# A change to a kernel

A Trainium2 kernel in Tile. Each change is traced through the code before it is run; then its result is given, and at the end why.

## The inputs

From the reference program:

~~~python
D_MODEL = 1024
BATCH = 1
SEQ = 256
DEPTH = 2
N_MIXERS = 3
D_HEAD = 64
ROT_DIM = D_HEAD // 4
ROPE_THETA = 500000.0
D_FF = 2816
PLE_DIM = 256
RMS_EPS = 1e-6
NEG_INF = -1e30
N_NORMS = 8
A_PAIRS = ((128, 1), (512, 4), (2048, 16))
A_HEADS = 8
A_BLOCK = 64
B_HEADS = 16
B_KV_HEADS = 4
B_RADIUS = 128
B_BLOCK = 128
C_HEADS = 16
GRID_W = 64
NA_ROWS = 8
NA_COLS = 16
NA_QC = 16
NA_KC = 2 * NA_QC
kernel_name = "hybrid_dilated_swa_natten_macaron"
_drawn_inputs = setup_inputs
def setup_inputs(seed: int = 0) -> dict:
    key = jax.random.key(seed)
    ks = jax.random.split(key, 16)
    f32 = jnp.float32
    def dense(k, shape, fan_in):
        return jax.random.normal(k, shape, f32) * (fan_in ** -0.5)
    n_a = len(range(0, DEPTH, N_MIXERS))
    n_b = len(range(1, DEPTH, N_MIXERS))
    n_c = len(range(2, DEPTH, N_MIXERS))
    ng = len(A_PAIRS)
    return {
        "x": jax.random.normal(ks[0], (BATCH, SEQ, D_MODEL), f32),
        "p": jax.random.normal(ks[1], (DEPTH, BATCH, SEQ, PLE_DIM), f32),
        "norm_g": 1.0 + 0.02 * jax.random.normal(ks[2], (DEPTH, N_NORMS, D_MODEL), f32),
        "ffn_wi": dense(ks[3], (DEPTH, 2, D_MODEL, 2 * D_FF), D_MODEL),
        "ffn_wo": dense(ks[4], (DEPTH, 2, D_FF, D_MODEL), D_FF),
        "ple_proj": dense(ks[5], (DEPTH, PLE_DIM, D_MODEL), PLE_DIM),
        "ple_gate": dense(ks[6], (DEPTH, D_MODEL, D_MODEL), D_MODEL),
        "a_wqkv": dense(ks[7], (n_a, D_MODEL, 3 * ng * A_HEADS * D_HEAD), D_MODEL),
        "a_wo": dense(ks[8], (n_a, A_HEADS * D_HEAD, D_MODEL), A_HEADS * D_HEAD),
        "b_wqkv": dense(ks[9], (n_b, D_MODEL, (B_HEADS + 2 * B_KV_HEADS) * D_HEAD), D_MODEL),
        "b_wo": dense(ks[10], (n_b, B_HEADS * D_HEAD, D_MODEL), B_HEADS * D_HEAD),
        "b_sink": 0.5 * jax.random.normal(ks[11], (n_b, B_HEADS), f32),
        "c_wqkv": dense(ks[12], (n_c, D_MODEL, 3 * C_HEADS * D_HEAD), D_MODEL),
        "c_wo": dense(ks[13], (n_c, C_HEADS * D_HEAD, D_MODEL), C_HEADS * D_HEAD),
        "c_rpb": 0.1 * jax.random.normal(ks[14], (n_c, C_HEADS, 2 * NA_ROWS - 1, 2 * NA_COLS - 1), f32),
    }
def setup_inputs(seed=0):
    import zlib
    import numpy as np
    out = dict(_drawn_inputs(seed))
    spreads = {}
    factors = {'b_sink': 8.0}
    for name, (base, spread) in spreads.items():
        noise = np.random.default_rng([zlib.crc32(name.encode()), seed]).standard_normal(out[name].shape)
        drawn = base * np.exp(spread * noise) if base else spread * noise
        out[name] = __import__('jax').numpy.asarray(drawn.astype(out[name].dtype))
    for name, factor in factors.items():
        out[name] = (out[name] * factor).astype(out[name].dtype)
    return out
~~~

## The kernel

This version passes the check below.

~~~python
from contextlib import ExitStack
import concourse.bass as bass
import concourse.tile as tile
from concourse import mybir
from concourse.masks import make_identity
from concourse._compat import with_exitstack
F32 = mybir.dt.float32
F32R = mybir.dt.float32r
I32 = mybir.dt.int32
AF = mybir.ActivationFunctionType
ALU = mybir.AluOpType
P = 128
D = 1024
KT = D // P
DFF = 2816
NJ = DFF // 256
DH = 64
EPS = 1e-6
LO = 512
RAWS = 5
SPLIT_A = False
M4 = 11
PREP = 6
E_AT = None
GATE_AT = 8
GATE_N = 4
FA = 5
FB = 5
AHEAD = 2
WARM = 9
PASSES = ((0, 0), (0, 1), (1, 0))
@with_exitstack
def trunk_kernel(ctx, tc, x, p, norm_g, ffn_wi, ffn_wo, ple_proj, ple_gate, a_wqkv, a_wo,
                 b_wqkv, b_wo, b_sink, rope, mask_a, mask_b, out):
    nc = tc.nc
    pool = lambda name, bufs, **kw: ctx.enter_context(tc.tile_pool(name=name, bufs=bufs, **kw))
    const = pool("const", 1)
    stat = pool("stat", 8)
    raws = pool("raws", RAWS)
    wts = pool("wts", 9)
    hgs = pool("hgs", 1)
    m4 = pool("m4", M4)
    w2 = pool("w2", 12)
    ps_y = pool("ps_y", 4, space=bass.MemoryType.PSUM)
    ps_a = pool("ps_a", 2, space=bass.MemoryType.PSUM)
    ps_t = pool("ps_t", 2, space=bass.MemoryType.PSUM)
    E = mybir.EngineType
    ident = const.tile([P, P], F32, name="ident")
    make_identity(nc, ident)
    h = [const.tile([P, D], F32, name=f"h{t}") for t in range(2)]
    def small():
        return stat.tile([P, 1], F32, name="small", tag="small", bufs=40)
    def w2_tile(shape, dt=F32):
        return w2.tile(shape, dt, name="w2t", tag="w2t")
    def m4_tile(shape, dt=F32):
        return m4.tile(shape, dt, name="m4t", tag="m4t")
    def bank(which, shape=(P, 512)):
        pl = {"y": ps_y, "a": ps_a, "t": ps_t}[which]
        return pl.tile(list(shape), F32, name=f"ps{which}", tag=f"ps{which}")
    def split(dst_hi, dst_lo, src):
        nc.scalar.copy(dst_hi, src)
        nc.vector.tensor_tensor(dst_lo, src, dst_hi.bitcast(F32), ALU.subtract)
    def weight(loads, later=False, big=False):
        raw = raws.tile([P, 1024], F32, name="raw", tag="raw")
        if big:
            w = [m4_tile([P, 1024], F32R) for _ in range(2)]
        else:
            pair = wts.tile([P, 2, 1024], F32R, name="w", tag="w")
            w = [pair[:, 0, :], pair[:, 1, :]]
        for dst, src in loads:
            nc.sync.dma_start(dst(raw), src)
        def cast(step):
            for i in range(0, 1024, step):
                nc.scalar.copy(w[0][:, i:i + step], raw[:, i:i + step])
            for i in range(0, 1024, LO):
                c = slice(i, i + LO)
                nc.vector.tensor_tensor(w[1][:, c], raw[:, c], w[0][:, c].bitcast(F32), ALU.subtract)
            return w
        if later:
            return lambda: cast(512)
        return cast(1024)
    def weight_kt2(src, c, cols, later=False):
        n = len(cols)
        wd = 512 // n
        v = src[c * 256:(c + 1) * 256, :].rearrange("(kt p) f -> p kt f", p=P)
        return weight([
            (lambda r, i=i: r.rearrange("p (kt f) -> p kt f", kt=2)[:, :, i * wd:(i + 1) * wd],
             v[:, :, c0:c0 + wd]) for i, c0 in enumerate(cols)], later)
    def weight_rows(src, k, big=False):
        return weight([(lambda r: r, src[k * P:(k + 1) * P, :])], big=big)
    def inv_rms(parts, factor):
        k = 256.0 / (3.0 * factor)
        accs = []
        for a in parts:
            junk = w2_tile([P, 512])
            s = small()
            nc.scalar.activation(junk, a, AF.Square, scale=k / 32.0, accum_out=s)
            accs.append(s)
        v, z0, t0, z1, t1, q, r = [small() for _ in range(7)]
        stt = nc.vector.scalar_tensor_tensor
        nc.vector.tensor_scalar(v, accs[0], accs[1], EPS * k * k, ALU.add, ALU.add)
        nc.vector.tensor_scalar(z0.bitcast(I32), v.bitcast(I32), -0.5, 1597463007.0 - 2.0 ** 31, ALU.mult, ALU.add)
        stt(t0, z0, z0, v, ALU.mult, ALU.mult)
        stt(z1, t0, -3.0, z0, ALU.add, ALU.mult)
        stt(t1, z1, z1, v, ALU.mult, ALU.mult)
        stt(q, t1, -40.0 / 3.0, t1, ALU.add, ALU.mult)
        stt(r, q, 80.0, z1, ALU.add, ALU.mult)
        return r
    def load_g(row):
        gb = const.tile([P, D], F32, name="gb", tag="gb", bufs=2)
        nc.sync.dma_start(gb, norm_g[row // 8, row % 8:row % 8 + 1, :].partition_broadcast(P))
        return gb
    class Act:
        def __init__(self, t, row):
            self.t, self.row, self.T, self._rstd = t, row, None, None
        def fin(self):
            if self.T is not None:
                return
            t = self.t
            self.T = hgs.tile([P, 2, D], F32R, name=f"hgT{t}", tag=f"hgT{t}")
            hgs_ = []
            for q in range(2):
                pt = bank("t")
                for k in range(4):
                    kk = 4 * q + k
                    nc.tensor.transpose(pt[:, k * P:(k + 1) * P], h[t][:, kk * P:(kk + 1) * P], ident)
                hg = w2_tile([P, 4, P])
                nc.vector.tensor_tensor(hg, pt.rearrange("p (k q) -> p k q", k=4),
                                        gcol[:, 4 * q:4 * q + 4, self.row].unsqueeze(2).broadcast_to([P, 4, P]), ALU.mult)
                hgs_.append(hg)
            for q, hg in enumerate(hgs_):
                qs = slice(q * 512, (q + 1) * 512)
                split(self.T[:, 0, qs], self.T[:, 1, qs], hg.rearrange("p k q -> p (k q)"))
        @property
        def rstd(self):
            if self._rstd is None:
                hh = h[self.t]
                self._rstd = inv_rms([hh[:, 0:512], hh[:, 512:1024]], 1.0)
            return self._rstd
    def boundary(t, y, gb, factor, row):
        yg = []
        for i in range(2):
            g = w2_tile([P, 512])
            nc.vector.tensor_tensor(g, y[i], gb[:, i * 512:(i + 1) * 512], ALU.mult)
            yg.append(g)
        r = inv_rms(y, factor)
        for i in range(2):
            s = slice(i * 512, (i + 1) * 512)
            nc.vector.scalar_tensor_tensor(h[t][:, s], yg[i], r, h[t][:, s], ALU.mult, ALU.add)
        if row is not None:
            return Act(t, row)
    def lhs(a, hl, k):
        return a.T[:, hl, k * P:(k + 1) * P]
    def nothing():
        pass
    def proj(ps, a, ws, mid=nothing, part=range(4), hi_first=False):
        a.fin()
        if hi_first:
            order = [(kk, n) for n in (0, 2, 1) for kk in range(8)]
            for i, (kk, n) in enumerate(order):
                xh, wh = PASSES[n]
                nc.tensor.matmul(ps, lhs(a, xh, kk), ws[kk // 2][wh][:, (kk % 2) * 512:(kk % 2 + 1) * 512],
                                 start=(i == 0), stop=(i == 23))
            return
        for c in part:
            for k in range(2):
                for n, (xh, wh) in enumerate(PASSES):
                    nc.tensor.matmul(ps, lhs(a, xh, 2 * c + k), ws[c][wh][:, k * 512:(k + 1) * 512],
                                     start=(c == 0 and k == 0 and n == 0), stop=(c == 3 and k == 1 and n == 2))
            if c == 1:
                mid()
    def rowprods(y, lhsf, ws, first=True, last=True, tail=2, after=None):
        n = len(ws)
        tail = min(tail, n) if last else 0
        def one(k, half):
            for i, (xh, wh) in enumerate(PASSES):
                nc.tensor.matmul(y[half], lhsf(k, xh), ws[k][wh][:, half * 512:(half + 1) * 512],
                                 start=(first and k == 0 and i == 0), stop=(last and k == n - 1 and i == 2))
        for k in range(n - tail):
            for half in range(2):
                one(k, half)
            if after:
                after(k)
        for half in range(2):
            for k in range(n - tail, n):
                one(k, half)
    def ffn(acts, wi, wo, g_row, row, nxt, first=None, hook=None):
        w1, w2s, sus, uT, y, fps = {}, {}, {}, {}, {}, {}
        if first:
            w1[0] = first[0]
        def f1(t, j, mid=nothing, part=range(4)):
            if j not in w1:
                w1[j] = [weight_kt2(wi, c, (j * 256, DFF + j * 256)) for c in range(4)]
            if 0 in part:
                fps[t] = bank("a")
            ps = fps[t]
            proj(ps, acts[t], w1[j], mid, part, first is not None and t == 0 and j == 0)
            if 3 not in part:
                return
            su = w2_tile([P, 2, 256])
            nc.scalar.activation(su[:, 0, :], ps[:, 0:256], AF.Silu, scale=acts[t].rstd)
            nc.vector.scalar_tensor_tensor(su[:, 1, :], ps[:, 256:512], acts[t].rstd, su[:, 0, :],
                                           ALU.mult, ALU.mult)
            sus[t, j] = su
        def tr(t, j):
            su = sus.pop((t, j))
            pt = bank("t")
            for f in range(2):
                nc.tensor.transpose(pt[:, f * P:(f + 1) * P], su[:, 1, f * P:(f + 1) * P], ident)
            u = w2_tile([P, 2, 256], F32R)
            split(u[:, 0, :], u[:, 1, :], pt[:, 0:256])
            uT[t, j] = u
        def f2(t, j):
            if j not in w2s:
                w2s[j] = [weight_rows(wo, 2 * j + f) for f in range(2)]
            if j == 0:
                y[t] = [bank("y") for _ in range(2)]
            u = uT.pop((t, j))
            rowprods(y[t], lambda f, hl: u[:, hl, f * P:(f + 1) * P], w2s[j], j == 0, j == NJ - 1)
        f1(0, 0)
        f1(0, 1, acts[1].fin)
        if first:
            first[1].close()
        tr(0, 0)
        f1(1, 0)
        tr(0, 1)
        f2(0, 0)
        f1(1, 1)
        tr(1, 0)
        f2(1, 0)
        for j in range(2, NJ - 1):
            f1(0, j)
            tr(1, j - 1)
            f1(1, j)
            tr(0, j)
            f2(0, j - 1)
            f2(1, j - 1)
            if hook:
                hook(j)
            if j == 2:
                gb = load_g(g_row)
                if first:
                    load_tokens([rp[:, t, :] for t in range(2)], rope)
        j = NJ - 1
        f1(0, j)
        tr(1, j - 1)
        f2(0, j - 1)
        tr(0, j)
        f1(1, j, part=(0, 1))
        f2(0, j)
        a0 = boundary(0, y[0], gb, 0.5, row)
        f1(1, j, part=(2, 3))
        f2(1, j - 1)
        nxt()
        tr(1, j)
        a0.fin()
        f2(1, j)
        a1 = boundary(1, y[1], gb, 0.5, row)
        return [a0, a1]
    rp = const.tile([P, 2, 32], F32, name="rp")
    def rope_(q, t, nh):
        v = q.rearrange("p (h d) -> p h d", d=DH)
        rt = w2_tile([P, 2, 8, 16])
        cc = rp[:, t, 0:16].unsqueeze(1).broadcast_to([P, nh, 16])
        sn = rp[:, t, 16:24].unsqueeze(1).broadcast_to([P, nh, 8])
        sp = rp[:, t, 24:32].unsqueeze(1).broadcast_to([P, nh, 8])
        a, b = rt[:, 0, 0:nh, :], rt[:, 1, 0:nh, :]
        nc.vector.tensor_tensor(b[:, :, 0:8], v[:, :, 8:16], sn, ALU.mult)
        nc.vector.tensor_tensor(b[:, :, 8:16], v[:, :, 0:8], sp, ALU.mult)
        nc.vector.tensor_tensor(a, v[:, :, 0:16], cc, ALU.mult)
        nc.vector.tensor_tensor(v[:, :, 0:16], a, b, ALU.add)
    def neg_scaled(a):
        r = small()
        nc.vector.tensor_scalar(r, a.rstd, -0.125, None, ALU.mult)
        return r
    def heads_T(src, dst, t, n):
        pt = bank("t")
        for i in range(n):
            nc.tensor.transpose(pt[:, i * P:(i + 1) * P], src[:, i * P:(i + 1) * P], ident)
        v = pt[:, 0:n * P].rearrange("p (n q) -> p n q", n=n)
        if len(dst) == 1:
            nc.scalar.copy(dst[0][:, :, t * P:(t + 1) * P], v)
        else:
            split(dst[0][:, :, t * P:(t + 1) * P], dst[1][:, :, t * P:(t + 1) * P], v)
    def score_mm(out, q, k, rows, qi, ki, qs, ks):
        if len(q) == 1:
            nc.tensor.matmul(out, q[0][rows, qi, qs], k[0][rows, ki, ks], start=True, stop=True)
        else:
            for n, (a, b) in enumerate(PASSES):
                nc.tensor.matmul(out, q[a][rows, qi, qs], k[b][rows, ki, ks], start=(n == 0), stop=(n == 2))
    def pv_out(o_ps, oT, slot):
        split(oT[:, 0, slot, :], oT[:, 1, slot, :], o_ps[:, 0:P])
    def transpose_p(sm_of, kts):
        pt = bank("t")
        for i, a in enumerate(kts):
            nc.tensor.transpose(pt[:, i * P:(i + 1) * P], sm_of(a), ident)
        pT = w2_tile([P, 4, P])
        nc.scalar.copy(pT, pt.rearrange("p (n q) -> p n q", n=4))
        return pT
    def out_proj(t, oTs, ws, y):
        rowprods(y, lambda k, hl: oTs[k // 4][:, hl, k % 4, :], ws)
    def mixer_a(acts, gb, row):
        msk = const.tile([P, 2, 512], F32, name="msk", tag="msk")
        nc.sync.dma_start(msk, mask_a.rearrange("(t p) k -> p t k", p=P))
        ns = {}
        def nscale(t):
            if t not in ns:
                ns[t] = neg_scaled(acts[t])
            return ns[t]
        V = {}
        qT, kT = {}, {}
        pend = []
        def flush():
            while pend:
                pend.pop()()
        def block(kind, g):
            ws = [weight_kt2(a_wqkv[0], c, ((kind * 3 + g) * 512,)) for c in range(4)]
            if kind == 2:
                dst = V[g] = m4_tile([P, 2, 512])
            else:
                dst = (qT, kT)[kind][g] = ([m4_tile([P, 4, 256], F32R) for _ in range(2)] if g == 0 and SPLIT_A
                                           else [m4_tile([P, 4, 256])])
            def one(t, mid=flush):
                ps = bank("a")
                proj(ps, acts[t], ws, mid)
                if kind == 2:
                    nc.scalar.activation(dst[:, t, :], ps, AF.Copy, scale=acts[t].rstd)
                    return
                q = w2_tile([P, 512])
                nc.scalar.activation(q, ps, AF.Copy, scale=nscale(t) if kind == 0 else acts[t].rstd)
                rope_(q, t, 8)
                pend.append(lambda: heads_T(q, dst, t, 4))
            return one
        def scores(t, pr):
            s = [bank("y") for _ in range(2)]
            qs = slice(t * P, (t + 1) * P)
            with tc.manual_schedule(engines={E.PE}):
                for g, (c0, ks) in enumerate(((0, slice(0, 256)), (256, qs), (384, qs))):
                    n = ks.stop - ks.start
                    for u in range(2):
                        score_mm(s[u][:, c0:c0 + n], qT[g], kT[g], slice(64 * u, 64 * u + 64), pr, pr, qs, ks)
            return [soft(t, x) for x in s]
        def soft(t, s):
            sm = w2_tile([P, 512])
            mn, den, rd = small(), small(), small()
            nc.vector.tensor_tensor_reduce(sm, s, msk[:, t, :], 1.0, 3e38, ALU.add, ALU.min, accum_out=mn)
            nc.scalar.activation(sm, sm, AF.Exp, scale=-1.0, bias=mn, accum_out=den)
            nc.vector.reciprocal(rd, den)
            nc.vector.tensor_scalar(sm, sm, rd, None, ALU.mult)
            return sm
        oT, pTs = {}, {}
        def trans(t, pr):
            pTs[t, pr] = [transpose_p(lambda i: sm[:, i * P:(i + 1) * P], range(4)) for sm in sms.pop((t, pr))]
        def values(t, pr):
            pT = pTs.pop((t, pr))
            o_ps = bank("a")
            with tc.manual_schedule(engines={E.PE}):
                for i, (g, kt) in enumerate(((0, 0), (0, 1), (1, t), (2, t))):
                    for u in range(2):
                        hd = 2 * pr + u
                        nc.tensor.matmul(o_ps[64 * u:64 * u + 64, 0:P], V[g][:, kt, hd * DH:(hd + 1) * DH],
                                         pT[u][:, i, :], start=(i == 0), stop=(i == 3))
            if pr == 0:
                oT[t] = m4_tile([P, 2, 4, P], F32R)
            pv_out(o_ps, oT[t], pr)
        b0 = block(2, 0)
        b0(0)
        b1 = block(2, 1)
        b1(0, acts[1].fin)
        b0(1)
        b1(1)
        for g in range(3):
            for kind in range(2):
                b = block(kind, g)
                b(0)
                b(1)
        b = block(2, 2)
        b(0)
        sms = {}
        units = [(t, pr) for t in range(2) for pr in range(4)]
        def score(n):
            if n < len(units):
                sms[units[n]] = scores(*units[n])
        b(1, lambda: score(0))
        return attend(units, score, trans, values, 1,
                      [lambda k=k: weight_rows(a_wo[0], k) for k in range(4)],
                      lambda t: [oT[t]], gb, row)
    def attend(units, score, trans, values, done, wload, oTs, gb, row, flush=nothing):
        ahead = AHEAD
        for n in range(done, ahead):
            score(n)
        trans(*units[0])
        res, ws = [], []
        def finish(t):
            if not ws:
                ws.extend(f() for f in wload)
            y = [bank("y") for _ in range(2)]
            out_proj(t, oTs(t), ws, y)
            res.append(boundary(t, y, gb, 1.0, row))
        for n, u in enumerate(units):
            score(n + ahead)
            if n == 0:
                flush()
            if n + 1 < len(units):
                trans(*units[n + 1])
            values(*u)
            if n == 4:
                finish(0)
        res[0].fin()
        finish(1)
        return res
    def mixer_b(acts, gb, row):
        msk = const.tile([P, 2, 512], F32, name="msk", tag="msk")
        nc.sync.dma_start(msk[:, :, 0:256], mask_b.rearrange("(t p) k -> p t k", p=P))
        nsk = const.tile([P, 16], F32, name="nsk")
        nc.sync.dma_start(nsk, b_sink[0:1, :].partition_broadcast(P))
        nc.vector.tensor_scalar(nsk, nsk, -1.0, None, ALU.mult)
        ns = {}
        def nscale(t):
            if t not in ns:
                ns[t] = neg_scaled(acts[t])
            return ns[t]
        V = m4_tile([P, 2, 256])
        kT = m4_tile([P, 2, 2, 256], F32R)
        kT = [kT[:, i] for i in range(2)]
        qT = [[m4_tile([P, 4, 256], F32R) for _ in range(2)] for _ in range(2)]
        pend = []
        def flush():
            while pend:
                pend.pop()()
        def kv_block():
            ws = [weight_kt2(b_wqkv[0], c, (1024,)) for c in range(4)]
            def one(t, mid=flush):
                ps = bank("a")
                proj(ps, acts[t], ws, mid)
                k = w2_tile([P, 512])
                nc.scalar.activation(k[:, 0:256], ps[:, 0:256], AF.Copy, scale=acts[t].rstd)
                nc.scalar.activation(V[:, t, :], ps[:, 256:512], AF.Copy, scale=acts[t].rstd)
                rope_(k[:, 0:256], t, 4)
                pend.append(lambda: heads_T(k, kT, t, 2))
            return one
        def q_block(a):
            ws = [weight_kt2(b_wqkv[0], c, (a * 512,)) for c in range(4)]
            def one(t, mid=flush):
                ps = bank("a")
                proj(ps, acts[t], ws, mid)
                q = w2_tile([P, 512])
                nc.scalar.activation(q.rearrange("p (i u d) -> p u i d", u=2, d=DH),
                                     ps.rearrange("p (u i d) -> p u i d", u=2, d=DH),
                                     AF.Copy, scale=nscale(t))
                rope_(q, t, 8)
                pend.append(lambda: heads_T(q, qT[a], t, 4))
            return one
        def scores(t, pr):
            a, ih = pr // 2, pr % 2
            s = [bank("y") for _ in range(2)]
            with tc.manual_schedule(engines={E.PE}):
                for i in range(2):
                    for n, (x, y) in enumerate(PASSES):
                        for u in range(2):
                            rows = slice(64 * u, 64 * u + 64)
                            nc.tensor.matmul(s[u][:, i * 256:(i + 1) * 256],
                                             qT[a][x][rows, 2 * ih + i, t * P:(t + 1) * P],
                                             kT[y][rows, a, :], start=(n == 0), stop=(n == 2))
            return [soft(t, x, 8 * a + 4 * u + 2 * ih) for u, x in enumerate(s)]
        def soft(t, s, hd0):
            sm = w2_tile([P, 2, 257])
            mn = stat.tile([P, 2], F32, name="pair", tag="pair", bufs=12)
            den = stat.tile([P, 2], F32, name="pair", tag="pair", bufs=12)
            rd = stat.tile([P, 2], F32, name="pair", tag="pair", bufs=12)
            nc.vector.tensor_copy(sm[:, :, 256], nsk[:, hd0:hd0 + 2])
            for i in range(2):
                nc.vector.tensor_tensor_reduce(sm[:, i, 0:256], s[:, i * 256:(i + 1) * 256], msk[:, t, 0:256], 1.0,
                                               nsk[:, hd0 + i:hd0 + i + 1], ALU.add, ALU.min,
                                               accum_out=mn[:, i:i + 1])
                nc.scalar.activation(sm[:, i, :], sm[:, i, :], AF.Exp, scale=-1.0, bias=mn[:, i:i + 1],
                                     accum_out=den[:, i:i + 1])
            nc.vector.reciprocal(rd, den)
            for i in range(2):
                nc.vector.tensor_scalar(sm[:, i, 0:256], sm[:, i, 0:256], rd[:, i:i + 1], None, ALU.mult)
            return sm
        oT, pTs = {}, {}
        def trans(t, pr):
            pTs[t, pr] = [transpose_p(lambda n: sm[:, n // 2, (n % 2) * P:(n % 2 + 1) * P], range(4))
                          for sm in sms.pop((t, pr))]
        def values(t, pr):
            a, ih = pr // 2, pr % 2
            pT = pTs.pop((t, pr))
            o_ps = bank("a")
            with tc.manual_schedule(engines={E.PE}):
                for i in range(2):
                    for kt in range(2):
                        for u in range(2):
                            kv = 2 * a + u
                            nc.tensor.matmul(o_ps[64 * u:64 * u + 64, i * P:(i + 1) * P],
                                             V[:, kt, kv * DH:(kv + 1) * DH], pT[u][:, 2 * i + kt, :],
                                             start=(kt == 0), stop=(kt == 1))
            if ih == 0:
                oT[t, a] = m4_tile([P, 2, 4, P], F32R)
            o = oT[t, a]
            split(o[:, 0, 2 * ih:2 * ih + 2, :].rearrange("p n q -> p (n q)"),
                  o[:, 1, 2 * ih:2 * ih + 2, :].rearrange("p n q -> p (n q)"), o_ps[:, 0:256])
        def wo_pair(k):
            a, i = divmod(k, 4)
            r0 = (8 * a + i) * DH
            return weight([(lambda r, u=u: r[64 * u:64 * u + 64, :], b_wo[0, r0 + 256 * u:r0 + 256 * u + 64, :])
                           for u in range(2)])
        b0 = kv_block()
        b0(0)
        b1 = q_block(0)
        b1(0, acts[1].fin)
        b0(1)
        b1(1)
        b = q_block(1)
        b(0)
        units = [(t, pr) for t in range(2) for pr in range(4)]
        sms = {}
        def score(n):
            if n < len(units):
                sms[units[n]] = scores(*units[n])
        def mid():
            flush()
            score(0)
        b(1, mid)
        return attend(units, score, trans, values, 1, [lambda k=k: wo_pair(k) for k in range(8)],
                      lambda t: [oT[t, 0], oT[t, 1]], gb, row, flush)
    def emb_load(layer):
        pin = w2_tile([P, 2, 256])
        load_tokens([pin[:, t, :] for t in range(2)], p[layer, 0])
        def prep():
            pt = bank("t")
            for k in range(2):
                for t in range(2):
                    c0 = k * 256 + t * P
                    nc.tensor.transpose(pt[:, c0:c0 + P], pin[:, t, k * P:(k + 1) * P], ident)
            pT = m4_tile([P, 2, 512], F32R)
            split(pT[:, 0, :], pT[:, 1, :], pt)
            return pT
        return prep
    def emb(layer, pT):
        ws = [weight_rows(ple_proj[layer], k) for k in range(2)]
        e = []
        for t in range(2):
            et = m4_tile([P, D])
            for i in range(2):
                ps = bank("a")
                for k in range(2):
                    for n, (xh, wh) in enumerate(PASSES):
                        nc.tensor.matmul(ps, pT[:, xh, k * 256 + t * P:k * 256 + (t + 1) * P],
                                         ws[k][wh][:, i * 512:(i + 1) * 512],
                                         start=(k == 0 and n == 0), stop=(k == 1 and n == 2))
                nc.scalar.activation(et[:, i * 512:(i + 1) * 512], ps, AF.Copy, scale=0.5)
            e.append(et)
        return e
    def ple(acts, e, layer, gb, row, pre):
        ws, res = [], []
        for t in range(2):
            acts[t].fin()
            if not ws:
                ws = pre + [weight_rows(ple_gate[layer], k) for k in range(len(pre), 8)]
            z = [bank("y") for _ in range(2)]
            if t == 0:
                rowprods(z, lambda k, hl: lhs(acts[0], hl, k), ws,
                         after=lambda k: acts[1].fin() if k == FA else None)
            else:
                rowprods(z, lambda k, hl: lhs(acts[1], hl, k), ws, tail=2 if row is not None else 8,
                         after=lambda k: res[0].fin() if k == FB and row is not None else None)
            r = small()
            nc.vector.tensor_scalar(r, acts[t].rstd, 0.5, None, ALU.mult)
            vs = []
            for i in range(2):
                s = slice(i * 512, (i + 1) * 512)
                th = w2_tile([P, 512])
                nc.scalar.activation(th, z[i], AF.Tanh, scale=r)
                nc.vector.scalar_tensor_tensor(e[t][:, s], th, 1.0, e[t][:, s], ALU.add, ALU.mult)
                vs.append(e[t][:, s])
            res.append(boundary(t, vs, gb, 1.0, row))
            if row is None:
                store_tokens(t)
        return res
    def load_tokens(dsts, src):
        v = src.rearrange("(m r) d -> r m d", r=4)
        for t in range(2):
            for s in range(2):
                nc.sync.dma_start(dsts[t][64 * s:64 * s + 64, :], v[2 * t + s])
    def store_tokens(t):
        v = out[0].rearrange("(m r) d -> r m d", r=4)
        for i in range(2):
            for s in range(2):
                c = slice(i * 512, (i + 1) * 512)
                nc.sync.dma_start(v[2 * t + s][:, c], h[t][64 * s:64 * s + 64, c])
    v = x[0].rearrange("(m r) d -> r m d", r=4)
    gall = m4_tile([16, D])
    nc.sync.dma_start(gall, norm_g.rearrange("l n d -> (l n) d"))
    for i in range(2):
        for r in range(2):
            nc.sync.dma_start(h[0][64 * r:64 * r + 64, i * 512:(i + 1) * 512], v[r][:, i * 512:(i + 1) * 512])
    first = [weight_kt2(ffn_wi[0, 0], c, (0, DFF), later=True) for c in range(4)]
    for r in range(2):
        nc.sync.dma_start(h[1][64 * r:64 * r + 64, :], v[2 + r])
    gcol = const.tile([P, KT, 16], F32, name="gcol")
    acts = [Act(t, 0) for t in range(2)]
    start = ExitStack()
    start.enter_context(tc.manual_schedule(engines={E.PE}))
    with tc.manual_schedule(engines={E.DVE, E.Activation}):
        warm = small()
        nc.vector.memset(warm, 0.0)
        nc.scalar.activation(warm, warm, AF.Silu)
        pw = bank("a")
        for i in range(WARM):
            nc.tensor.matmul(pw[:, 0:P], ident, ident, start=True, stop=True)
        pt = bank("t")
        for k in range(KT):
            nc.tensor.transpose(pt[:, 16 * k:16 * k + 16], gall[:, k * P:(k + 1) * P], ident[0:16, 0:16])
        nc.vector.tensor_copy(gcol.rearrange("p k n -> p (k n)"), pt[:, 0:16 * KT])
        acts[0].fin()
        first = [f() for f in first]
        acts[0].rstd
    for layer in range(2):
        b = 8 * layer
        acts = ffn(acts, ffn_wi[layer, 0], ffn_wo[layer, 0], b + 1, b + 2, nothing, None if layer else (first, start))
        acts = (mixer_a if layer == 0 else mixer_b)(acts, load_g(b + 3), b + 4)
        box, pre = {}, []
        prep = emb_load(layer)
        def hook(j):
            if j == PREP:
                box["pT"] = prep()
            if j == E_AT:
                box["e"] = emb(layer, box["pT"])
            if j == GATE_AT:
                for k in range(GATE_N):
                    pre.append(weight_rows(ple_gate[layer], k, True))
        def nxt():
            if E_AT is None:
                box["e"] = emb(layer, box["pT"])
        acts = ffn(acts, ffn_wi[layer, 1], ffn_wo[layer, 1], b + 5, b + 6, nxt, None, hook)
        acts = ple(acts, box["e"], layer, load_g(b + 7), b + 8 if layer == 0 else None, pre)
_INS = ['x', 'p', 'norm_g', 'ffn_wi', 'ffn_wo', 'ple_proj', 'ple_gate', 'a_wqkv', 'a_wo', 'b_wqkv', 'b_wo', 'b_sink']
_OUT = (1, 256, 1024)
def _tables():
    import numpy as np
    n = 256
    pos = np.arange(n, dtype=np.float32)
    inv = np.float32(500000.0) ** (-np.arange(0, 16, 2, dtype=np.float32) / np.float32(16))
    ang = pos[:, None] * inv[None, :].astype(np.float32)
    c, s = np.cos(ang).astype(np.float32), np.sin(ang).astype(np.float32)
    rope = np.concatenate([c, c, -s, s], axis=1)
    order = np.concatenate([np.arange(r, n, 4) for r in range(4)])
    rel = order[None, :] - order[:, None]
    big = np.float32(1e30)
    zero = np.float32(0.0)
    own = np.stack([np.arange(128) + 128 * (i // 128) for i in range(n)])
    orel = np.take_along_axis(rel, own, axis=1)
    ma = np.concatenate([
        np.where(np.abs(rel) <= 64, zero, big),
        np.where((orel % 4 == 0) & (np.abs(orel) <= 256), zero, big),
        np.where((orel % 16 == 0) & (np.abs(orel) <= 1024), zero, big)], axis=1).astype(np.float32)
    mb = np.where(np.abs(rel) <= 128, zero, big).astype(np.float32)
    return {"rope": rope, "mask_a": ma, "mask_b": mb}
def kernel(**inputs):
    import numpy as _np
    import concourse.bacc as _bacc
    import concourse.tile as _tile
    from concourse.bass_utils import run_bass_kernel_spmd as _run
    nc = _bacc.Bacc("TRN2", target_bir_lowering=False, num_devices=1)
    arrays, args = {}, []
    for name, a in [(n, inputs[n]) for n in _INS] + list(_tables().items()):
        a = _np.ascontiguousarray(a)
        arrays[f"in_{name}_dram"] = a
        args.append(nc.dram_tensor(f"in_{name}_dram", a.shape, mybir.dt.from_np(a.dtype), kind="ExternalInput").ap())
    args.append(nc.dram_tensor("out_dram", _OUT, F32, kind="ExternalOutput").ap())
    with _tile.TileContext(nc) as tc:
        trunk_kernel(tc, *args)
    r = _run(nc, [arrays], core_ids=[0])
    return r.results[0]["out_dram"]
~~~

## The check

Each version is built for the chip and then run in the instruction-level simulator with its race detector on. The run must end, and the outputs must be finite and agree with the reference within bounds. A version can fail by a data race, a semaphore race, a deadlock, NaN or inf, wrong values, a read of memory that it has not written, or a refusal by the build. The simulator fills memory that was never written with NaN and refuses most reads of bytes that still belong to an earlier tile. Tile gives a tile its slot at its first write; tiles of one tag take their slots in the order in which the code first writes them, while other ready work may be reordered; a deadlock over slots is found when the kernel is built.

## Change 1, to the kernel above

~~~diff
--- before.py
+++ after.py
@@ -290,13 +290,22 @@
                 nc.tensor.matmul(out, q[a][rows, qi, qs], k[b][rows, ki, ks], start=(n == 0), stop=(n == 2))
     def pv_out(o_ps, oT, slot):
         split(oT[:, 0, slot, :], oT[:, 1, slot, :], o_ps[:, 0:P])
-    def transpose_p(sm_of, kts):
-        pt = bank("t")
-        for i, a in enumerate(kts):
-            nc.tensor.transpose(pt[:, i * P:(i + 1) * P], sm_of(a), ident)
-        pT = w2_tile([P, 4, P])
-        nc.scalar.copy(pT, pt.rearrange("p (n q) -> p n q", n=4))
-        return pT
+    def transpose_p(sms):
+        pts = [bank("t") for _ in range(2)]
+        with tc.manual_schedule(engines={E.PE}):
+            for first in range(2):
+                for i in range(4):
+                    for u in range(2):
+                        rows = slice(64 * u, 64 * u + 64)
+                        s, pt = sms[u ^ first], pts[u ^ first]
+                        nc.tensor.transpose(pt[:, i * P + 64 * u:i * P + 64 * u + 64], s(i)[rows, :],
+                                            ident[rows, rows])
+        pTs = []
+        for pt in pts:
+            pT = w2_tile([P, 4, P])
+            nc.scalar.copy(pT, pt.rearrange("p (n q) -> p n q", n=4))
+            pTs.append(pT)
+        return pTs
     def out_proj(t, oTs, ws, y):
         rowprods(y, lambda k, hl: oTs[k // 4][:, hl, k % 4, :], ws)
     def mixer_a(acts, gb, row):
@@ -350,7 +359,7 @@
             return sm
         oT, pTs = {}, {}
         def trans(t, pr):
-            pTs[t, pr] = [transpose_p(lambda i: sm[:, i * P:(i + 1) * P], range(4)) for sm in sms.pop((t, pr))]
+            pTs[t, pr] = transpose_p([lambda i, sm=sm: sm[:, i * P:(i + 1) * P] for sm in sms.pop((t, pr))])
         def values(t, pr):
             pT = pTs.pop((t, pr))
             o_ps = bank("a")
@@ -481,8 +490,8 @@
             return sm
         oT, pTs = {}, {}
         def trans(t, pr):
-            pTs[t, pr] = [transpose_p(lambda n: sm[:, n // 2, (n % 2) * P:(n % 2 + 1) * P], range(4))
-                          for sm in sms.pop((t, pr))]
+            pTs[t, pr] = transpose_p([lambda n, sm=sm: sm[:, n // 2, (n % 2) * P:(n % 2 + 1) * P]
+                                      for sm in sms.pop((t, pr))])
         def values(t, pr):
             a, ih = pr // 2, pr % 2
             pT = pTs.pop((t, pr))
~~~

### Trace

1. The diff, hunk by hunk.
- Hunk 1, `transpose_p`: takes two accessors `sms` instead of one. It allocates two `bank("t")` tiles (tag `pst`, pool `ps_t`, bufs 2). It issues 16 transposes of 64 rows each under `tc.manual_schedule(engines={E.PE})`, with operands `s(i)[rows, :]` and `ident[rows, rows]`. Two `nc.scalar.copy` into two `w2t` tiles of shape `[P, 4, P]` follow.
- Hunk 2, `mixer_a.trans`: passes a list of two lambdas, bound with `sm=sm`.
- Hunk 3, `mixer_b.trans`: the same, with the `[P, 2, 257]` view.

2. Lambda binding and list order. `sms.pop((t, pr))` yields the two `soft` results in order u = 0, 1. Each lambda captures its own `sm` by default argument. `pts[j]` is written only from `sms[j]`, since both use the index `u ^ first`. `pTs` is built in the order of `pts`, so `pT[u]` in `values` is still the head-u tile. The parameter `sms` and the loop variable `first` are locals of `transpose_p` and leave the outer dict and the outer `first` list untouched.

3. Shapes and partitions of one transpose. `s(i)[rows, :]` is 64 query partitions by 128 key columns. Its transpose is 128 partitions by 64 columns, and the output `pt[:, i * P + 64 * u:i * P + 64 * u + 64]` is `[128, 64]`. `ident[rows, rows]` is the 64×64 identity block on the diagonal, starting at partition 0 or 64, the same start as the data. The Trainium skill, "TensorE: Matmul & The Clock Gate", states that the row tile position follows the SBUF start partition of the operands and the column position follows the output's start partition, at 0/32/64/96. Here the positions are (0, 0) and (64, 0), both allowed. The inputs are SBUF fp32 and the output is PSUM fp32, at column offsets that are multiples of 256 bytes.

4. Coverage of each bank. Label `pts[0]` bank A and `pts[1]` bank B.
- first=0, i=0: u=0 writes A cols 0:64 from rows 0:64; u=1 writes B cols 64:128 from rows 64:128.
- first=0, i=2: A cols 256:320; B cols 320:384.
- first=0, i=3: A cols 384:448; B cols 448:512.
- first=1, i=0: u=0 writes B cols 0:64 from rows 0:64; u=1 writes A cols 64:128 from rows 64:128.
- first=1, i=3: B cols 384:448; A cols 448:512.
Each bank receives 8 writes of 64 columns, 512 columns in all, on all 128 partitions, with no column written twice. Column `i * P + 64 * u + r` holds query `64 * u + r` of block i, which is the layout of the old full transpose. The copy `pt.rearrange("p (n q) -> p n q", n=4)` therefore reads only written bytes with the right values.

5. Written-bits. Each column is written once by a standalone transpose, so nothing is meant to accumulate. A later first-flag write clears bits in the bank but leaves the data of earlier columns in place. The values survive until the copy.

6. Slots. Can two live `pst` tiles with bufs 2 deadlock? They fill the pool, so any earlier `pst` tile must be released first. In the two mixers the earlier tiles come from `heads_T`, `fin` or the previous `trans`. Each has its reader traced directly after its transposes (`nc.scalar.copy`, `split`, or the `hg` multiply), before this call. The two new tiles are released by the two copies, which need `w2t` slots. The sequence of `w2t` allocations per call is unchanged at two `pT` tiles. In `attend` the live set around `trans(n+1)` is about 2 `sm` for unit n+1, 2 for n+2, 2 `pT` for n and 2 new `pT`: 8 of 12. One thing is new: both `sm` tiles stay live until the last transposes, before the first `pT` copy. That case is inside the count of 8. At n = 4 `finish(0)` adds `yg` and `junk` tiles, traced after `trans(5)` and `values(4)`; no transpose waits on them, and no cycle appears.

7. PE order under `manual_schedule`. The 16 transposes are pinned in code order. Their producers are the `tensor_scalar` normalisations in `soft` for both heads, fed by score matmuls traced in an earlier `score(n)`. Nothing in the block waits on a PE instruction traced later.

8. Row tiles and banks. Do writes from different row tiles reach one bank with nothing but PE queue order between them? The issue sequence as (row tile, bank):
- #0 (0, A), #1 (64, B), #2 (0, A), #3 (64, B), #4 (0, A), #5 (64, B), #6 (0, A), #7 (64, B)
- #8 (0, B), #9 (64, A), #10 (0, B), #11 (64, A), and so on to #14 (0, B), #15 (64, A).
Inside each half the alternation keeps neighbours in different banks. At the switch from first=0 to first=1 it breaks: #7 is row tile 64 into B, cols 448:512, and #8 is row tile 0 into B, cols 0:64, back to back. Bank A also changes row tile, from #6 (0) to #9 (64), three instructions apart.

9. Is that pair ordered? Both outputs are `pt[:, ...]`, all 128 partitions, so they share all four quadrants of bank B. The columns are disjoint, so no data dependence links #7 and #8. Tile gives two TensorE writes in one bank queue order only, which is not enough across row tiles. The Trainium skill, "PSUM — Partial Sum Buffer", states that different row tiles may not access one bank at the same time, that software must synchronise them, and that such a pair raised the collision error at four or more columns; these writes have 64. The tensor page also gives a start gap of about 4 ns for matmuls on distinct row groups, so #8 begins while #7 is still writing. No printed line puts a wait between them.

10. Contrast with the unchanged code. In `scores` row tile `64 * u` always writes `s[u]`, its own PSUM tile. In `values` the two writers of `o_ps` differ in output partitions `64 * u:64 * u + 64`, which are column tiles in different quadrants. The new `transpose_p` is the only place where one tile takes both row tiles.

11. Weighing. Shapes, coverage, binding, written-bits and slots all close. The fault left is the unordered pair #7/#8 in bank B, with #6/#9 in bank A behind it. It is pinned by the manual PE order, so it arises on every schedule, first at `trans(*units[0])` in `attend` for `mixer_a`. A refusal at build time of the 64-row transpose or of the bank sharing is possible, but no printed line shows it. The forecast is a PSUM bank conflict between row tiles, reported as a data race.

Verdict before the run: it fails with a data race (chance of passing: 22 in 100).

### Result

The version failed with a data race.

~~~text
PsumBankConflict: PSUM bank conflict (core 0): PE WRITE(pst_2705) and the earlier PE WRITE(pst_2705) both use PSUM bank 6, partitions 0-31, and nothing orders them: the earlier instruction is PE instruction #1392 and engine PE is only synchronized with PE instructions through #1376. PSUM collision: two Tensor Engine matmuls from different row tiles (stationary operands at SBUF partitions 64 and 0, tiling mode 64x128) write the same PSUM bank quadrant (partitions 0-127 and 0-127) without ordering. The PE array runs different row tiles of one tiling mode concurrently; on trn2 this is NRT error 1004 (PSUM_COLLISION) at 4 or more fp32 columns per matmul and silently wrong sums at 1-2 columns.
Prior Instruction I-2715 :  PE Matmult out=[dt.float32@pst_2705_set+448:[[512, 128], [1, 64]]] in=[dt.float32@ident_85_set+8256:[[128, 64], [1, 64]], dt.float32@w2t_2656_set+33152:[[512, 64], [1, 128]]] start_tensor_calc=True stop_tensor_calc=True is_transpose=True tile_size=(64, 128) tile_position=(64, 0) 
Current Instruction I-2716 :  PE Matmult out=[dt.float32@pst_2705_set:[[512, 128], [1, 64]]] in=[dt.float32@ident_85_set:[[128, 64], [1, 64]], dt.float32@w2t_2656_set:[[512, 64], [1, 128]]] start_tensor_calc=True stop_tensor_calc=True is_transpose=True tile_size=(64, 128) tile_position=(0, 0) 
~~~

## Trying a fix

Steps 8 and 9 found it: I-2715 (+448, tile_position (64, 0)) is #7 and I-2716 (+0, tile_position (0, 0)) is #8, both in `pst_2705`, bank 6. Each row tile needs a PSUM tile of its own; that also separates #6/#9. Both mixers share `transpose_p`, so one repair serves.

~~~diff
--- before.py
+++ after.py
@@ -298,11 +298,13 @@
                     for u in range(2):
                         rows = slice(64 * u, 64 * u + 64)
-                        s, pt = sms[u ^ first], pts[u ^ first]
-                        nc.tensor.transpose(pt[:, i * P + 64 * u:i * P + 64 * u + 64], s(i)[rows, :],
+                        c0 = 256 * first + 64 * i
+                        nc.tensor.transpose(pts[u][:, c0:c0 + 64], sms[first](i)[rows, :],
                                             ident[rows, rows])
         pTs = []
-        for pt in pts:
+        for hd in range(2):
             pT = w2_tile([P, 4, P])
-            nc.scalar.copy(pT, pt.rearrange("p (n q) -> p n q", n=4))
+            for u in range(2):
+                nc.scalar.copy(pT[:, :, 64 * u:64 * u + 64],
+                               pts[u][:, 256 * hd:256 * hd + 256].rearrange("p (n q) -> p n q", n=4))
             pTs.append(pT)
         return pTs
~~~

Row tile `64 * u` now writes only `pts[u]`: two heads times four blocks times 64 columns fill its 512 columns once. Four copies restore the old `pT` layout, and their reads guard bank reuse. Slot counts stay at two `pst` and two `w2t` tiles. The new risks are the strided copies and a second fault hidden behind the first, such as a slot deadlock or a further bank conflict; the failing version already built, which makes the deadlock unlikely. Chance of passing: 90 in 100.

The patched version passed the check.

The run confirms that the conflict is gone and that the build and the values hold with `pts[u]` fed by one row tile; the patched version was not run on a chip. The patch cures the fault and adds no wait between transposes. The interleaving of the two row tiles stays. It gives up one bank per head: two copies become four, and each `pT` now reads both banks.

## Why change 1 failed

The rule comes from the message and from the Trainium skill, "PSUM — Partial Sum Buffer", which agree: different row tiles of one tiling mode may not write one bank quadrant unsynchronised, and the error comes from four fp32 columns up. These writes have 64, so by that rule a chip would raise it too (not run). The original transposes took all 128 rows, so no second row tile existed.

The trace in hindsight. The forecast was right. Step 8 decided it by listing the seam of the `first` loop, and step 9 supplied the rule.

Step 6 has one false clause, "no transpose waits on them": the transposes of `res[0].fin()` read `h[t]`, which `boundary` writes from `yg[i]`. Its live count of 8 recounts correctly, and its conclusion holds, since the build found no slot deadlock.

The run of change 1 also settles the doubt of step 11: the build accepted the 64-row transposes and the shared bank. The #6/#9 pair went unreported. The values of step 4 were not run to the end in that version; the patched version, which passed, keeps the `pT` layout but not the bank layout. Step 9 carried the 4 ns gap over from 32-row tiles, a guess for 64.

To carry over. When a change splits matmuls or transposes into row tiles by slicing operand partitions, list (row tile, PSUM tile) for every instruction across loop seams, and check that no PSUM tile takes two row tiles of one tiling mode on the same quadrants without a wait or an explicit drain; disjoint columns and PE queue order do not protect it.
